# A change to a kernel

A Trainium2 kernel in Tile for eight cores. Each change is traced through the code before it is run; then its result is given, and at the end why.

## The inputs

From the reference program:

~~~python
D_MODEL = 1024
BATCH = 1
SEQ = 512
DEPTH = 1
DEC_BATCH = 1
DEC_SEQ = 256
PAST_LEN = 128
D_MIX = D_MODEL
D_ATT = D_MIX // 2
D_CONV = D_MIX - D_ATT
ATT_HEAD_DIM = 64
N_ATT_HEADS = D_ATT // (2 * ATT_HEAD_DIM)
N_MAPS = 2 * N_ATT_HEADS
V_HEAD_DIM = 2 * ATT_HEAD_DIM
CONV_WIDTH = 3
D_IN = 3 * D_ATT + 3 * D_CONV
Q_BLOCK = 128
NUM_BUCKETS = 32
MAX_DISTANCE = 128
N_GROUPS = 4
EXPERTS_PER_GROUP = 4
N_EXPERTS = N_GROUPS * EXPERTS_PER_GROUP
TOP_K_IN_GROUP = 2
D_EXPERT = 256
PLE_DIM = 256
EPS = 1e-6
kernel_name = "hymba_diffattn_shortconv_hmoe_encoder"
_drawn_inputs = setup_float32
def setup_float32(seed: int = 0) -> dict:
    key = jax.random.key(0)
    ks = jax.random.split(key, 26)
    f32 = jnp.float32
    nrm = lambda k, shape, s: jax.random.normal(k, shape, f32) * s
    gain = lambda k, shape: 1.0 + 0.02 * jax.random.normal(k, shape, f32)
    return {
        "x_prompt": nrm(ks[0], (BATCH, SEQ, D_MODEL), 1.0),
        "x_sample": nrm(ks[1], (DEC_BATCH, DEC_SEQ, D_MODEL), 1.0),
        "p_prompt": nrm(ks[2], (DEPTH, BATCH, SEQ, PLE_DIM), 1.0),
        "p_sample": nrm(ks[3], (DEPTH, DEC_BATCH, DEC_SEQ, PLE_DIM), 1.0),
        "norm_mix": gain(ks[4], (DEPTH, D_MODEL)),
        "w_in": nrm(ks[5], (DEPTH, D_MODEL, D_IN), D_MODEL ** -0.5),
        "q_norm": gain(ks[6], (DEPTH, ATT_HEAD_DIM)),
        "k_norm": gain(ks[7], (DEPTH, ATT_HEAD_DIM)),
        "lambda_q1": nrm(ks[8], (DEPTH, ATT_HEAD_DIM), 0.1),
        "lambda_k1": nrm(ks[9], (DEPTH, ATT_HEAD_DIM), 0.1),
        "lambda_q2": nrm(ks[10], (DEPTH, ATT_HEAD_DIM), 0.1),
        "lambda_k2": nrm(ks[11], (DEPTH, ATT_HEAD_DIM), 0.1),
        "attn_sub_norm": gain(ks[12], (DEPTH, V_HEAD_DIM)),
        "conv_w": nrm(ks[13], (DEPTH, CONV_WIDTH, D_CONV), CONV_WIDTH ** -0.5),
        "w_out": nrm(ks[14], (DEPTH, D_MIX, D_MODEL), D_MIX ** -0.5),
        "rel_bias": nrm(ks[15], (NUM_BUCKETS, N_MAPS), 0.1),
        "norm_ffn": gain(ks[16], (DEPTH, D_MODEL)),
        "w_group": nrm(ks[17], (DEPTH, D_MODEL, N_GROUPS), D_MODEL ** -0.5),
        "b_group": nrm(ks[18], (DEPTH, N_GROUPS), 0.01),
        "w_erouter": nrm(ks[19], (DEPTH, D_MODEL, N_EXPERTS), D_MODEL ** -0.5),
        "b_erouter": nrm(ks[20], (DEPTH, N_EXPERTS), 0.01),
        "w_gate_up": nrm(ks[21], (DEPTH, N_EXPERTS, D_MODEL, 2 * D_EXPERT), D_MODEL ** -0.5),
        "w_down": nrm(ks[22], (DEPTH, N_EXPERTS, D_EXPERT, D_MODEL), D_EXPERT ** -0.5),
        "w_ple_proj": nrm(ks[23], (DEPTH, PLE_DIM, D_MODEL), PLE_DIM ** -0.5),
        "w_ple_gate": nrm(ks[24], (DEPTH, D_MODEL, D_MODEL), D_MODEL ** -0.5),
        "ple_norm": gain(ks[25], (DEPTH, D_MODEL)),
    }
def setup_float32(seed=0):
    import zlib
    import numpy as np
    out = dict(_drawn_inputs(seed))
    spreads = {}
    factors = {'q_norm': 3.594,
     'k_norm': 2.901,
     'lambda_k1': 8.0,
     'lambda_q2': 8.0,
     'attn_sub_norm': 4.706,
     'norm_ffn': 2.847,
     'b_group': 6.245,
     'b_erouter': 5.25,
     'ple_norm': 7.369}
    for name, (base, spread) in spreads.items():
        noise = np.random.default_rng([zlib.crc32(name.encode()), seed]).standard_normal(out[name].shape)
        drawn = base * np.exp(spread * noise) if base else spread * noise
        out[name] = __import__('jax').numpy.asarray(drawn.astype(out[name].dtype))
    for name, factor in factors.items():
        out[name] = (out[name] * factor).astype(out[name].dtype)
    return out
def setup_inputs():
    return {k: jnp.asarray(v).astype(jnp.bfloat16) for k, v in setup_float32(0).items()}
~~~

## The kernel

This version passes the check below. Parts that the changes do not touch are left out, as marked.

~~~python
import numpy as np
import ml_dtypes
from concourse import mybir, bass
from concourse.libnrt import get_dma_mask_from_physical, logical_to_physical_core_id, PhysicalAddress
from concourse.kernels.custom_comms.operand import DstId, remote_transfer
F32 = mybir.dt.float32
BF = mybir.dt.bfloat16
FR = mybir.dt.float32r
I32 = mybir.dt.int32
ALU = mybir.AluOpType
ACT = mybir.ActivationFunctionType
AX = mybir.AxisListType
GROUP = [list(range(8))]
EPS = 1e-6
SUBSCALE = 1.0 - (0.8 - 0.6 * 1.0)
CAP = 128
CORES = ("core_a", "core_b", "hbm")
PAIRS = ("core_a", "core_b")
def input_shard_spec():
    return {
        "conv_w": (None, None, PAIRS),
        "rel_bias": (None, PAIRS),
        "w_gate_up": (None, CORES, None, None),
        "w_down": (None, CORES, None, None),
    }
def _bucket_onehot():
    rel = np.arange(-512, 512)
    n = np.abs(rel)
    b = np.where(n < 8, n, 8)
    for i, th in enumerate([8, 12, 16, 23, 32, 46, 64, 91]):
        b = np.where(n >= th, 8 + i, b)
    b = b + np.where(rel > 0, 16, 0)
    m = np.zeros((32, 1024), np.float32)
    m[b, np.arange(1024)] = 1.0
    return m.astype(ml_dtypes.bfloat16)
def _consts():
    ident = np.eye(128)
    anti = np.eye(128)[::-1]
    blk = np.kron(np.eye(2), np.ones((64, 64))) / 64.0
    full = np.ones((128, 128)) / 128.0
    tri = np.triu(np.ones((128, 128)), 1)
    ones = np.ones((128, 128))
    iota1 = np.tile(np.arange(1, 129)[None, :], (128, 1))
    return np.concatenate([ident, anti, blk, full, tri, ones, iota1], axis=1).astype(ml_dtypes.bfloat16)
def p2p(tc, cc, sem, plan, post=None):
    for arm in tc.SwitchCoreId([mybir.EngineType.Pool], n=128):
        me = arm.logical % 8
        base = arm.logical - me
        ps = arm.pa.phys
        jobs = []
        for dr, dst, src, ne in plan(me):
            pd = logical_to_physical_core_id(base + dr, arm.node_id_4, trn_type="TRN2")
            jobs.append((get_dma_mask_from_physical(ps, pd), pd, dst, src, ne))
        jobs.sort(key=lambda j: bin(j[0]).count("1"))
        narrow = 0xFFFF
        for j in jobs:
            narrow &= j[0]
        taken, tr = 0, []
        for mask, pd, dst, src, ne in jobs:
            es = [e for e in range(16) if (mask & ~taken) >> e & 1]
            if mask == 0xFFFF and narrow != 0xFFFF:
                es.sort(key=lambda e: narrow >> e & 1)
            assert len(es) >= ne
            m = sum(1 << e for e in es[:ne])
            taken |= m
            pa = PhysicalAddress.from_phys(pd)
            tr.append(remote_transfer(dst_ids=[DstId(rid=pa.rid, pnc=pa.pnc)], dma_engine_mask=m,
                                      remote_sem=sem.sem, src=src, dst=dst))
        cc.remote_dma_fused(tr)
        if post:
            post(me)
def kernel(tc, ins, outs):
# ... lines 73 to 79 left out
    td = nc.dram_tensor("bias_line", [2, 1280], BF)
# ... lines 81 to 88 left out
    ):
        epst = W.tile([128, 1], F32, name="epst")
        nc.vector.memset(epst[:], EPS)
        warm = W.tile([128, 2], F32, name="warm")
        nc.vector.memset(warm[:], 1.0)
        def table(func):
            nc.scalar.activation(out=warm[:, 1:2], in_=warm[:, 0:1], func=func)
        def rsq(out, v, eps=True):
            if eps:
                nc.scalar.activation(out=out, in_=v, func=ACT.Sqrt, bias=epst[:v.shape[0], :], scale=1.0)
            else:
                nc.scalar.activation(out=out, in_=v, func=ACT.Sqrt)
            nc.vector.reciprocal(out, out)
        def acc(name="acc"):
            return PS.tile([128, 512], F32, tag="acc", bufs=4, name=name)
        def tpt(name="tpt"):
            return PS.tile([128, 1024], BF, tag="tpt", bufs=2, name=name)
        def small(name="small"):
            return PS.tile([128, 512], F32, tag="small", bufs=1, name=name)
        kvr = B.tile([128, 2, 768], BF, name="kvr")
        ora = B.tile([128, 4, 192], BF, name="ora")
        orc = B.tile([128, 4, 192], BF, name="orc")
        hall = B.tile([96, 2, 8, 512], BF, name="hall")
        call = B.tile([96, 8, 4], BF, name="call")
        prcv = B.tile([96, 2, 8, 512], BF, name="prcv")
        fall = hall
        xp, xs = ins["x_prompt"], ins["x_sample"]
        gd = nc.gpsimd
        xt = B.tile([128, 3, 1024], BF, name="xt")
        xh = B.tile([2, 1024], BF, name="xh")
        cst = W.tile([128, 7 * 128], BF, name="cst")
        gmix = W.tile([128, 8], BF, name="gmix")
        win = W.tile([128, 6, 8, 128], BF, name="win")
        Q, K, V, BG, CG, XC = range(6)
        wv = ins["w_in"][0].rearrange("(k q) n -> q k n", q=128)
        halo = W.tile([128, 2], F32, name="halo")
        wg = W.tile([128, 8, 1024], BF, name="wg")
# ... lines 126 to 146 left out
        rb = W.tile([32, 2], BF, name="rb")
        qg = W.tile([128, 1], BF, name="qg")
        kg = W.tile([128, 1], BF, name="kg")
        sg = W.tile([128, 1], BF, name="sg")
        cw = W.tile([128, 3], BF, name="cw")
        lams = W.tile([128, 4, 64], BF, name="lams")
# ... lines 153 to 161 left out
        ident = cst[:, 0:128]
# ... lines 163 to 168 left out
        wout = W.tile([128, 8, 1024], BF, name="wout")
        xres = B.tile([96, 1024], BF, name="xres")
        pe_in = B.tile([96, 256], BF, name="pe_in")
        wproj = W.tile([128, 2, 1024], BF, name="wproj")
        gple = W.tile([96, 1024], BF, name="gple")
        gfb = W.tile([128, 8], BF, name="gfb")
        gT = W.tile([128, 8], F32, name="gT")
        wr = W.tile([128, 8, 24], BF, name="wr")
        wrf = W.tile([128, 8, 24], F32, name="wrf")
        gwr = W.tile([128, 2, 8, 24], BF, name="gwr")
        brb = W.tile([96, 20], BF, name="brb")
        brep = W.tile([96, 24], F32, name="brep")
        wgu = W.tile([128, 2, 8, 512], BF, name="wgu")
        wd = W.tile([128, 2, 2, 1024], BF, name="wd")
# ... lines 183 to 186 left out
        def load_mid():
            gd.tensor_copy(xres[0:1, 0:1], kvr[0:1, 0, 0:1])
            nc.sync.dma_start(out=xres[0:64, :], in_=xp[0, bass.ds(own * 64, 64), :])
            nc.sync.dma_start(out=xres[64:96, :], in_=xs[0, bass.ds(own * 32, 32), :])
            nc.sync.dma_start(out=pe_in[0:64, :], in_=ins["p_prompt"][0, 0, bass.ds(own * 64, 64), :])
            nc.sync.dma_start(out=pe_in[64:96, :], in_=ins["p_sample"][0, 0, bass.ds(own * 32, 32), :])
            nc.sync.dma_start(out=wproj[:], in_=ins["w_ple_proj"][0].rearrange("(k q) n -> q k n", q=128))
            for e in range(2):
                gv = ins["w_gate_up"][0, e].rearrange("(k q) n -> q k n", q=128)
                for hh in range(2):
                    nc.sync.dma_start(out=wgu[:, e, 4 * hh:4 * hh + 4], in_=gv[:, 4 * hh:4 * hh + 4])
                nc.sync.dma_start(out=wd[:, e], in_=ins["w_down"][0, e].rearrange("(k q) n -> q k n", q=128))
        def load_late():
            gd.tensor_copy(wg[0:1, 0, 0:1], call[0:1, 0, 0:1])
            wg_v = ins["w_ple_gate"][0].rearrange("(k q) n -> q k n", q=128)
            for k in range(0, 8, 2):
                nc.sync.dma_start(out=wg[:, k:k + 2], in_=wg_v[:, k:k + 2])
        def load_small():
            for w_ in (gple, wr[:, 0], gfb, brb):
                gd.tensor_copy(w_[0:1, 0:1], kvr[0:1, 0, 0:1])
            gd.memset(wr[:, :, 4:8], 0.0)
            gd.memset(brep[:], -3.0e38)
            with nc.allow_non_contiguous_dma(reason="router"):
                gd.dma_start(out=gfb[:], in_=ins["norm_ffn"][0].rearrange("(k q) -> q k", q=128))
                gd.dma_start(out=wr[:, :, 0:4], in_=ins["w_group"][0].rearrange("(k q) n -> q k n", q=128))
                gd.dma_start(out=wr[:, :, 8:24], in_=ins["w_erouter"][0].rearrange("(k q) n -> q k n", q=128))
            gd.dma_start(out=brb[:, 0:4], in_=ins["b_group"][0:1, :].to_broadcast([96, 4]))
            gd.dma_start(out=brb[:, 4:20], in_=ins["b_erouter"][0:1, :].to_broadcast([96, 16]))
            gd.dma_start(out=gple[:], in_=ins["ple_norm"][0:1, :].to_broadcast([96, 1024]))
        def router_weights():
            gd.tensor_copy(gT[:], gfb[:])
            gd.tensor_copy(brep[:, 0:4], brb[:, 0:4])
            gd.tensor_copy(brep[:, 8:24], brb[:, 4:20])
            gd.tensor_tensor(out=wrf[:], in0=wr[:], in1=gT[:].unsqueeze(2).to_broadcast([128, 8, 24]), op=ALU.mult)
            gd.tensor_copy(gwr[:, 0], wrf[:])
            gd.tensor_tensor(out=gwr[:, 1], in0=wrf[:], in1=gwr[:, 0], op=ALU.subtract)
        with tc.collective(replica_groups=GROUP, shared_outs=[kvr[:], ora[:], orc[:], hall[:], call[:], prcv[:]],
                           sems=10) as cc, tc.manual_schedule(engines={mybir.EngineType.PE, mybir.EngineType.Activation, mybir.EngineType.DVE, mybir.EngineType.SP}):
            gm32 = B.tile([128, 8], F32, name="gm32")
            zt = TP.tile([128, 768], BF, name="zt", tag="full", bufs=1)
            nc.vector.memset(zt[:, 0:512], 0.0)
            hhl = B.tile([128, 2, 8, 386], BF, name="hhl")
            ms = B.tile([128, 4], F32, name="ms")
            rr = B.tile([128, 4], F32, name="rr")
            id32 = W.tile([128, 128], F32, name="id32")
            nc.gpsimd.tensor_copy(id32[:], ident)
            bcol = W.tile([128, 4], F32, name="bcol")
            gcols = B.tile([128, 3], F32, name="gcols")
            cw32 = B.tile([128, 3], F32, name="cw32")
# ... lines 236 to 245 left out
            def square(j):
                junk = TP.tile([128, 1024], BF, name="junk", bufs=1)
                if j < 3:
                    nc.scalar.activation(out=junk[:], in_=xt[:, j, :], func=ACT.Square, scale=1.0 / 32.0,
                                         accum_out=ms[:, j:j + 1])
                else:
                    nc.scalar.activation(out=junk[:2], in_=xh[:, :], func=ACT.Square, scale=1.0 / 32.0,
                                         accum_out=ms[:2, 3:4])
            def proj(o_, blk_, n, k0, k1):
                for k in range(k0, k1):
                    for l in range(2):
                        nc.tensor.matmul(o_[:, 0:n], lhsT=win[:, blk_, k, :], rhs=hhl[:, l, k, 0:n],
                                         start=k == 0 and l == 0, stop=k == 7 and l == 1)
            def xpose(k):
                t = tpt() if k % 2 else PS.tile([128, 1024], BF, tag="acc", bufs=4, name="tpa")
                for j in range(3):
                    nc.tensor.transpose(t[:, 128 * j:128 * j + 128], xt[:, j, 128 * k:128 * k + 128], ident)
                nc.scalar.activation(out=hhl[:, 0, k, 0:384], in_=t[:, 0:384], func=ACT.Copy, scale=gm32[:, k:k + 1])
                nc.vector.scalar_tensor_tensor(out=hhl[:, 1, k, 0:384], in0=t[:, 0:384], scalar=gm32[:, k:k + 1],
                                               in1=hhl[:, 0, k, 0:384], op0=ALU.mult, op1=ALU.subtract)
            def xpose_halo():
                t = tpt()
                for k in range(8):
                    nc.tensor.transpose(t[:, 2 * k:2 * k + 2], xh[:, 128 * k:128 * k + 128], ident[:2, :2])
                hf = TP.tile([128, 8, 2], F32, name="hf", bufs=1)
                nc.vector.tensor_tensor(out=hf[:], in0=t[:, 0:16].rearrange("q (k n) -> q k n", k=8),
                                        in1=gm32[:].unsqueeze(2).to_broadcast([128, 8, 2]), op=ALU.mult)
                nc.vector.tensor_copy(hhl[:, 0, :, 384:386], hf[:])
                nc.vector.tensor_tensor(out=hhl[:, 1, :, 384:386], in0=hf[:], in1=hhl[:, 0, :, 384:386],
                                        op=ALU.subtract)
            def sq_of(src, n=384):
                sq = TP.tile([128, 384], F32, name="sq")
                nc.scalar.activation(out=sq[:, 0:n], in_=src, func=ACT.Square)
                return sq
            def tok_sums(sq, col, w, nj=3):
                m_ = small()
                for j in range(nj):
                    nc.tensor.matmul(m_[:, w * j:w * j + w], lhsT=sq[:, 128 * j:128 * j + 128], rhs=bcol[:, col:col + w],
                                     start=True, stop=True)
                return m_
            def qk_scale(m_):
                y = TP.tile([128, 6], F32, name="y6")
                nc.vector.tensor_tensor(out=y[:], in0=m_[:, 0:6], in1=e6[:].rearrange("q j m -> q (j m)"), op=ALU.add)
                rsq(y[:], y[:], False)
                return y
# ... lines 291 to 303 left out
            def gained(src, gcol, n=384):
                g_ = TP.tile([128, 384], F32, name="gd_")
                nc.scalar.activation(out=g_[:, 0:n], in_=src, func=ACT.Copy, scale=gcol)
                return g_
            def normed(src, sp, hi, lo):
                full = TP.tile([128, 384], F32, name="full", bufs=1)
                nc.vector.tensor_tensor(out=full[:], in0=src[:], in1=sp[:, 0:384], op=ALU.mult)
                nc.scalar.activation(out=hi, in_=full[:], func=ACT.Copy)
                nc.vector.tensor_tensor(out=lo, in0=full[:], in1=hi, op=ALU.subtract)
            wm = PS.tile([128, 512], F32, tag="otp", bufs=1, name="wm")
# ... lines 314 to 325 left out
            kvo = B.tile([128, 2, 768], BF, name="kvo")
            BT = ((0, 512), (512, 1024), (1024, 1280))
            e6 = B.tile([128, 3, 2], F32, name="e6")
            def bias_line(i_):
                c0, c1 = BT[i_]
                tp_ = acc("bt") if i_ == 2 else PS.tile([128, 512], F32, tag="tpt", bufs=2, name="bt")
                nc.tensor.matmul(tp_[0:2, 0:c1 - c0], lhsT=rb[:], rhs=oh[:, c0:c1], start=True, stop=True)
                if i_ == 0:
                    nc.scalar.activation(out=tline[:, c0:c1], in_=tp_[0:2, 0:c1 - c0], func=ACT.Copy)
                else:
                    nc.vector.tensor_copy(tline[:, c0:c1], tp_[0:2, 0:c1 - c0])
# ... lines 337 to 356 left out
            def vproj(j):
                for k in range(8):
                    for l in range(2):
                        nc.tensor.matmul(vp[:, 128 * j:128 * j + 128], lhsT=hhl[:, l, k, 128 * j:128 * j + 128],
                                         rhs=win[:, V, k, :], start=k == 0 and l == 0, stop=k == 7 and l == 1)
# ... lines 362 to 370 left out
            vf = TP.tile([128, 384], F32, name="vf", tag="full", bufs=1)
# ... lines 372 to 376 left out
            toep = B.tile([128, 2, 896], BF, name="toep")
# ... lines 378 to 388 left out
            qn = B.tile([128, 2, 384], BF, name="qn")
            normed(qg_, qsp, qn[:, 0], qn[:, 1])
            proj(cp_, CG, 386, 2, 8)
            osa = B.tile([128, 4, 2, 96], BF, name="osa")
            osc = B.tile([128, 4, 2, 96], BF, name="osc")
# ... lines 394 to 396 left out
            wm_ = PS.tile([128, 512], F32, tag="otp", bufs=1, name="wm0")
            for _ in range(4):
                nc.tensor.matmul(wm_[:], lhsT=ident, rhs=cst[:, 0:512], start=True, stop=True)
            rb_ = B.tile([128, 386], F32, name="rb_")
            nc.scalar.activation(out=rb_[:], in_=rbp[:, 0:386], func=ACT.Copy)
            csb = B.tile([128, 386], F32, name="csb")
            gd.tensor_tensor(out=csb[:], in0=rb_[:], in1=rb_[:], op=ALU.mult)
            lam = B.tile([128, 4], F32, name="lam")
            lj = B.tile([128, 2, 64], F32, name="lj")
# ... lines 406 to 411 left out
            otp = PS.tile([128, 512], F32, tag="otp", bufs=1, name="otp")
# ... lines 413 to 428 left out
            def soft(j, scs):
                n = 512 if j < 2 else 256
                pr = []
                sums = TP.tile([128, 4], F32, name="sums")
                for m in range(2):
                    nmx = TP.tile([128, 1], F32, name="nmx", bufs=4)
                    nc.vector.tensor_reduce(out=nmx[:], in_=scs[m][:, 0:n], axis=AX.X, op=ALU.max, negate=True)
                    pt_ = TP.tile([128, 512], F32, name=f"pt{m}", bufs=3 - m)
                    nc.scalar.activation(out=pt_[:, 0:n], in_=scs[m][:, 0:n], func=ACT.Exp, bias=nmx[:], scale=1.0,
                                         accum_out=sums[:, m:m + 1])
                    pr.append(pt_)
                return pr, sums
            def mixed(j, pr, sums):
                n = 512 if j < 2 else 256
                nc.vector.reciprocal(sums[:, 2:4], sums[:, 0:2])
                nc.vector.scalar_tensor_tensor(out=sums[:, 3:4], in0=sums[:, 0:1], scalar=sums[:, 3:4],
                                               in1=lam[:, 2:3], op0=ALU.mult, op1=ALU.mult)
                dg = TP.tile([128, 128], F32, name="dg", bufs=3)
                nc.scalar.activation(out=dg[:], in_=id32[:], func=ACT.Copy, scale=sums[:, 2:3])
                nc.vector.scalar_tensor_tensor(out=pr[0][:, 0:n], in0=pr[1][:, 0:n], scalar=sums[:, 3:4],
                                               in1=pr[0][:, 0:n], op0=ALU.mult, op1=ALU.add)
                return pr[0], dg
            def trans_mm(j, aa, dg):
                nk = 4 if j < 2 else 2
                at = PS.tile([128, 512], F32, tag="tpt", bufs=2, name="at") if j < 2 else small("at")
                for k in range(nk):
                    nc.tensor.matmul(at[:, 128 * k:128 * k + 128], lhsT=aa[:, 128 * k:128 * k + 128], rhs=dg[:],
                                     start=True, stop=True)
                return at
            def trans_hi(j, at):
                n = 512 if j < 2 else 256
                ats = TP.tile([128, 2, 512], BF, name="ats", bufs=3)
                nc.scalar.activation(out=ats[:, 0, 0:n], in_=at[:, 0:n], func=ACT.Copy)
                return ats
            def trans_lo(j, at, ats):
                n = 512 if j < 2 else 256
                nc.vector.tensor_tensor(out=ats[:, 1, 0:n], in0=at[:, 0:n], in1=ats[:, 0, 0:n], op=ALU.subtract)
            def pv(j, ats):
                nk = 4 if j < 2 else 2
                for k in range(nk):
                    src = kvo if k < nk // 2 else kvr
                    vt = 384 + (128 * (k % (nk // 2)) if j < 2 else 256)
                    for i_, (a_, b_) in enumerate(((0, 0), (0, 1), (1, 0))):
                        nc.tensor.matmul(otp[:, 128 * j:128 * j + 128], lhsT=src[:, a_, vt:vt + 128],
                                         rhs=ats[:, b_, 128 * k:128 * k + 128], start=k == 0 and i_ == 0,
                                         stop=k == nk - 1 and i_ == 2)
            SEGS = ((0, 256, 0, 64), (256, 128, 64, 32))
            onf = B.tile([128, 4, 96], F32, name="onf")
# ... lines 477 to 485 left out
            yp = B.tile([128, 388], F32, name="yp")
            ypv = bass.AP(tensor=yp[:].tensor, offset=yp[:].offset, ap=[yp[:].ap[0], [258, 2], [1, 1]])
            yh = B.tile([128, 2, 1], F32, name="yh")
# ... lines 489 to 501 left out
            ca = B.tile([128, 386], F32, name="ca")
            cb = B.tile([128, 386], F32, name="cb")
# ... lines 504 to 515 left out
            cnf = B.tile([128, 4, 96], F32, name="cnf")
# ... lines 517 to 521 left out
            trans_lo(2, at2, t2)
            nc.scalar.activation(out=osc[:, :, 0, :], in_=cnf[:], func=ACT.Copy)
            table(ACT.Sqrt)
            nc.vector.tensor_tensor(out=osc[:, :, 1, :], in0=cnf[:], in1=osc[:, :, 0, :], op=ALU.subtract)
# ... lines 526 to 530 left out
            pv(2, t2)
            osq = sq_of(otp[:, 0:384])
            om = tok_sums(osq, 2, 1)
            oy = TP.tile([128, 3], F32, name="oy")
            rsq(oy[:], om[:, 0:3])
            og = gained(otp[:, 0:384], gcols[:, 2:3])
            xps = [acc("xo0"), acc("xo1")]
            def outproj(hh, a, src, first, last, qs=range(4)):
                cs = slice(512 * hh, 512 * hh + 512)
                if first:
                    nc.tensor.matmul(xps[hh][:96, :], lhsT=ident[:96, :96], rhs=xres[:, cs], start=True, stop=False)
                for q in qs:
                    for l in range(2):
                        nc.tensor.matmul(xps[hh][:96, :], lhsT=src[:, q, 96 * l:96 * l + 96],
                                         rhs=wout[:, 4 * a + q, cs], start=False, stop=last and q == 3 and l == 1)
            outproj(0, 1, orc, True, False, (0,))
# ... lines 547 to 556 left out
            router_weights()
            outproj(0, 1, orc, False, False, (1, 2, 3))
            pT = B.tile([128, 2, 96], BF, name="pT")
            t = tpt()
            for k in range(2):
                nc.tensor.transpose(t[:, 96 * k:96 * k + 96], pe_in[:, 128 * k:128 * k + 128], ident[:96, :96])
            nc.vector.tensor_copy(pT[:], t[:, 0:192].rearrange("q (k n) -> q k n", k=2))
            outproj(1, 1, orc, True, False)
            eh = B.tile([96, 1024], F32, name="eh")
            es_ = B.tile([96, 4], F32, name="es_")
            ep = []
            for hh in range(2):
                e_ = acc("ep")
                for k in range(2):
                    nc.tensor.matmul(e_[:96, :], lhsT=pT[:, k, :], rhs=wproj[:, k, 512 * hh:512 * hh + 512],
                                     start=k == 0, stop=k == 1)
                junk = TP.tile([128, 1024], BF, name="junk", bufs=1)
                nc.scalar.activation(out=junk[:96, 0:512], in_=e_[:96, :], func=ACT.Square, scale=1.0 / 32.0,
                                     accum_out=es_[:, hh:hh + 1])
                ep.append(e_)
            nc.vector.tensor_tensor(out=es_[:, 2:3], in0=es_[:, 0:1], in1=es_[:, 1:2], op=ALU.add)
            rsq(es_[:, 3:4], es_[:, 2:3])
            nc.vector.tensor_scalar(out=es_[:, 3:4], in0=es_[:, 3:4], scalar1=0.5, scalar2=None, op0=ALU.mult)
            x1h = B.tile([96, 1024], BF, name="x1h")
            x1l = B.tile([96, 1024], BF, name="x1l")
            fin = B.tile([96, 2, 512], BF, name="fin")
            comb = B.tile([96, 8, 4], BF, name="comb")
            nc.vector.memset(comb[:, :, 3:4], 0.0)
            st = B.tile([96, 8], F32, name="st")
            x1T = B.tile([128, 2, 2, 4, 96], BF, name="x1T")
            rt = B.tile([96, 32], F32, name="rt")
            t1 = B.tile([96, 8], F32, name="t1")
            t2 = B.tile([96, 8], F32, name="t2")
            for t_ in (t1, t2):
                nc.vector.memset(t_[:], 1.0e38)
            def filler(n, name):
                wm_ = small(name)
                for _ in range(n):
                    nc.tensor.matmul(wm_[:], lhsT=ident, rhs=cst[:, 0:512], start=True, stop=True)
            def spare(hh):
                sem = cc.sems[2 if hh == 0 else 8]
                inc = cc.remote_dma_broadcast_einops(hall[:, hh], x1h[:, 512 * hh:512 * hh + 512], remote_sem=sem,
                                                     repeat="R p f -> S p R f")
                cc.wait_inc(sem, inc, acquire=[hall[:, hh]])
            def square_x1(hh):
                junk = TP.tile([128, 1024], BF, name="junk", bufs=1)
                nc.scalar.activation(out=junk[:96, 0:512], in_=xps[hh][:96, :], func=ACT.Square, scale=1.0 / 32.0,
                                     accum_out=st[:, hh:hh + 1])
            def half_T(hh, l, src, t):
                for k in range(4):
                    c = 512 * hh + 128 * k
                    nc.tensor.transpose(t[:, 384 * l + 96 * k:384 * l + 96 * k + 96], src[:, c:c + 128],
                                        ident[:96, :96])
            def evac_hi(hh, t):
                nc.scalar.activation(out=x1T[:, hh, 0], in_=t[:, 0:384].rearrange("q (k n) -> q k n", k=4), func=ACT.Copy)
            def evac_lo(hh, t):
                nc.vector.tensor_copy(x1T[:, hh, 1], t[:, 384:768].rearrange("q (k n) -> q k n", k=4))
            lp = PS.tile([128, 512], F32, tag="otp", bufs=1, name="lp")
            def logits(hh, a_):
                for b_ in range(2 - a_):
                    for k in range(4):
                        nc.tensor.matmul(lp[:96, 0:24], lhsT=x1T[:, hh, a_, k, :], rhs=gwr[:, b_, 4 * hh + k, :],
                                         start=hh == 0 and a_ + b_ + k == 0, stop=hh == 1 and a_ == 1 and k == 3)
# ... lines 620 to 631 left out
            half_T(0, 1, x1l, tl0)
            nc.scalar.activation(out=x1h[:, 512:1024], in_=xps[1][:96, :], func=ACT.Copy)
            spare(1)
            evac_lo(0, tl0)
            nc.vector.tensor_tensor(out=x1l[:, 512:1024], in0=xps[1][:96, :], in1=x1h[:, 512:1024], op=ALU.subtract)
            logits(0, 0)
            th1 = tpt()
            half_T(1, 0, x1h, th1)
            evac_hi(1, th1)
            square_x1(1)
            nc.scalar.activation(out=st[:, 2:3], in_=st[:, 1:2], func=ACT.Sqrt, bias=st[:, 4:5], scale=1.0)
            logits(0, 1)
            tl1 = tpt()
            half_T(1, 1, x1l, tl1)
            evac_lo(1, tl1)
            nc.vector.reciprocal(st[:, 3:4], st[:, 2:3])
            logits(1, 0)
            logits(1, 1)
            table(ACT.Exp)
            filler(13, "wm1")
            nc.vector.tensor_copy(comb[:, :, 2:3], st[:, 3:4].unsqueeze(1).to_broadcast([96, 8, 1]))
            lg = B.tile([96, 24], F32, name="lg")
            nc.vector.scalar_tensor_tensor(out=lg[:], in0=lp[:96, 0:24], scalar=st[:, 3:4], in1=brep[:], op0=ALU.mult,
                                           op1=ALU.add)
            nc.vector.tensor_reduce(out=t1[:, 0:1], in_=lg[:, 0:8], axis=AX.X, op=ALU.max)
            g8 = rt[:, 0:8]
            nc.vector.match_replace(out=g8, in_to_replace=t1[:], in_values=lg[:, 0:8], imm_value=3.0e38)
            nc.vector.tensor_scalar(out=rt[:, 8:9], in0=t1[:, 0:1], scalar1=-1.0, scalar2=None, op0=ALU.mult)
            nc.vector.tensor_scalar(out=rt[:, 0:4], in0=g8[:, 0:4], scalar1=2.0e38, scalar2=-3.0e38, op0=ALU.is_lt,
                                    op1=ALU.mult)
            gexp = B.tile([96, 4], F32, name="gexp")
            nc.scalar.activation(out=gexp[:], in_=lg[:, 0:4], func=ACT.Exp, bias=rt[:, 8:9], scale=1.0,
                                 accum_out=rt[:, 9:10])
            el = B.tile([96, 16], F32, name="el")
            nc.vector.tensor_tensor(out=el[:].rearrange("q (g j) -> q g j", g=4),
                                    in0=lg[:, 8:24].rearrange("q (g j) -> q g j", g=4),
                                    in1=rt[:, 0:4].unsqueeze(2).to_broadcast([96, 4, 4]), op=ALU.add)
            m8 = rt[:, 16:24]
            nc.vector.max(out=m8, in_=el[:])
            nc.vector.tensor_copy(t2[:, 0:2], m8[:, 0:2])
            nc.vector.tensor_scalar(out=rt[:, 10:11], in0=m8[:, 0:1], scalar1=-1.0, scalar2=None, op0=ALU.mult)
            e16 = B.tile([96, 16], F32, name="e16")
            sel = B.tile([96, 16], F32, name="sel")
            nc.scalar.activation(out=e16[:], in_=el[:], func=ACT.Exp, bias=rt[:, 10:11], scale=1.0)
            nc.vector.match_replace(out=sel[:], in_to_replace=t2[:], in_values=el[:], imm_value=3.0e38)
            nc.vector.reciprocal(rt[:, 11:12], rt[:, 9:10])
            nc.vector.scalar_tensor_tensor(out=e16[:], in0=sel[:], scalar=2.0e38, in1=e16[:], op0=ALU.is_ge,
                                           op1=ALU.mult, accum_out=rt[:, 12:13])
            nc.vector.reciprocal(rt[:, 13:14], rt[:, 12:13])
            nc.vector.tensor_scalar(out=comb[:, :, 0:2], in0=e16[:].rearrange("q (w e) -> q w e", w=8), scalar1=rt[:, 13:14], scalar2=rt[:, 11:12], op0=ALU.mult,
                                    op1=ALU.mult)
# ... lines 683 to 686 left out
            for hh in range(2):
                nc.vector.scalar_tensor_tensor(out=eh[:, 512 * hh:512 * hh + 512], in0=ep[hh][:96, :],
                                               scalar=es_[:, 3:4], in1=gple[:, 512 * hh:512 * hh + 512],
                                               op0=ALU.mult, op1=ALU.mult)
            mk = B.tile([96, 8, 2], BF, name="mk")
            nc.vector.tensor_scalar(out=mk[:], in0=call[:, :, 0:2], scalar1=0.0, scalar2=None, op0=ALU.is_gt)
            c32 = B.tile([96, 8, 4], F32, name="c32")
            nc.vector.tensor_copy(c32[:], call[:])
            pp = PS.tile([128, 512], F32, tag="otp", bufs=1, name="pp")
            ppv = pp[:96, 0:16].rearrange("q (r e) -> q r e", r=8)
            nc.tensor.matmul(pp[:96, 0:16], lhsT=tri[:96, :96], rhs=mk[:].rearrange("q r e -> q (r e)"), start=True,
                             stop=False)
            for r in range(7):
                nc.tensor.matmul(ppv[:, r + 1:8, :], lhsT=ones[:96, :96],
                                 rhs=mk[:, r:r + 1, :].to_broadcast([96, 7 - r, 2]), start=False, stop=r == 6)
            pos1 = B.tile([96, 16], F32, name="pos1")
            nc.vector.scalar_tensor_tensor(out=pos1[:], in0=pp[:96, 0:16], scalar=1.0,
                                           in1=mk[:].rearrange("q r e -> q (r e)"), op0=ALU.add, op1=ALU.mult)
            cnt = B.tile([1, 2], F32, name="cnt")
            cnti = B.tile([1, 1], I32, name="cnti")
            def count():
                cntp = small("cntp")
                for r in range(8):
                    nc.tensor.matmul(cntp[0:1, 0:2], lhsT=ones[:96, 0:1], rhs=mk[:, r, :], start=r == 0, stop=r == 7)
                nc.vector.tensor_reduce(out=cnt[:, 0:1], in_=cntp[0:1, 0:2], axis=AX.X, op=ALU.max)
                nc.vector.tensor_copy(cnti[:], cnt[:, 0:1])
# ... lines 713 to 718 left out
            def moe_round(rnd):
                if rnd == 0:
                    pos = pos1
                else:
                    pos = TP.tile([96, 16], F32, name="posr")
# ... lines 724 to 733 left out
                for r in range(8):
                    for k in range(8):
                        nc.tensor.matmul(gp[k // 2][:, 256 * (k % 2):256 * (k % 2) + 256],
                                         lhsT=hall[:, k // 4, r, 128 * (k % 4):128 * (k % 4) + 128],
                                         rhs=pg[:, r].rearrange("q e c -> q (e c)"), start=r == 0 and k % 2 == 0,
                                         stop=r == 7 and k % 2 == 1)
                for r in range(8):
                    for e in range(2):
# ... lines 742 to 744 left out
                for k in range(8):
                    src = gp[k // 2][:, 256 * (k % 2):256 * (k % 2) + 256]
                    if k // 2 % 2:
                        nc.vector.tensor_scalar(out=xg[:, k, :], in0=src, scalar1=gT[:, k:k + 1], scalar2=None,
                                                op0=ALU.mult)
                    else:
                        nc.scalar.activation(out=xg[:, k, :], in_=src, func=ACT.Copy, scale=gT[:, k:k + 1])
                acs = []
                for e in range(2):
# ... lines 754 to 758 left out
                    th = TP.tile([128, 256], F32, name="th", tag="ats", bufs=3)
# ... lines 760 to 762 left out
                    ac = TP.tile([128, 256], BF, name="ac")
# ... lines 764 to 776 left out
                for hh in range(2):
                    for e in range(2):
# ... lines 779 to 784 left out
                        else:
                            nc.scalar.activation(out=ysb[:, e, 512 * hh:512 * hh + 512], in_=y_[:], func=ACT.Copy)
            def scatter(rnd, hh):
                for r in range(8):
                    o_ = acc("so")
                    for e in range(2):
                        nc.tensor.matmul(o_[:96, :], lhsT=ptw[:, e, r, :], rhs=ysb[:, e, 512 * hh:512 * hh + 512],
                                         start=e == 0, stop=e == 1)
                    if rnd:
                        nc.vector.tensor_tensor(out=psend[:, hh, r], in0=o_[:96, :], in1=psend[:, hh, r], op=ALU.add)
                    elif r % 2:
                        nc.vector.tensor_copy(psend[:, hh, r], o_[:96, :])
                    else:
                        nc.scalar.activation(out=psend[:, hh, r], in_=o_[:96, :], func=ACT.Copy)
            x2b = TP.tile([96, 1024], BF, name="x2b", tag="junk", bufs=1)
            x2T = x1T[:].rearrange("q a b k n -> q (a b) k n")
            def send(hh):
                sem = cc.sems[4 if hh == 0 else 7]
                inc = cc.remote_dma_broadcast_einops(prcv[:, hh], psend[:, hh], remote_sem=sem,
                                                     rearrange="R p S f -> S p R f")
                cc.wait_inc(sem, inc, acquire=[prcv[:, hh]])
            o0 = outs[0][0].rearrange("(u w t) d -> t w u d", u=2, w=4)
            o1 = outs[1][0].rearrange("(u w t) d -> t w u d", u=2, w=4)
            def finish():
                sm = [PS.tile([128, 512], F32, tag=t_, bufs=1, name="sum") for t_ in ("otp", "small")]
                zz = [acc("z0"), acc("z1")]
                for hh in range(2):
                    for i_, src in enumerate((x1h, x1l)):
                        nc.tensor.matmul(sm[hh][:96, :], lhsT=ident[:96, :96], rhs=src[:, 512 * hh:512 * hh + 512],
                                         start=i_ == 0, stop=False)
                def total(hh):
                    cs = slice(512 * hh, 512 * hh + 512)
                    for r in range(8):
                        nc.tensor.matmul(sm[hh][:96, :], lhsT=ident[:96, :96], rhs=prcv[:, hh, r], start=False,
                                         stop=r == 7)
                    nc.scalar.activation(out=x2b[:, cs], in_=sm[hh][:96, :], func=ACT.Copy)
                def turn(hh):
                    t = tpt()
                    for k in range(4):
                        nc.tensor.transpose(t[:, 96 * k:96 * k + 96],
                                            x2b[:, 512 * hh + 128 * k:512 * hh + 128 * k + 128], ident[:96, :96])
                    nc.vector.tensor_copy(x2T[:, hh], t[:, 0:384].rearrange("q (k n) -> q k n", k=4))
                def gate(h_, hh):
                    for k in range(4):
                        nc.tensor.matmul(zz[h_][:96, :], lhsT=x2T[:, hh, k, :],
                                         rhs=wg[:, 4 * hh + k, 512 * h_:512 * h_ + 512], start=hh == 0 and k == 0,
                                         stop=hh == 1 and k == 3)
                total(0)
                turn(0)
                gate(0, 0)
                total(1)
                gate(1, 0)
                turn(1)
                gate(0, 1)
                gate(1, 1)
                for hh in range(2):
                    cs = slice(512 * hh, 512 * hh + 512)
                    th2 = TP.tile([96, 512], F32, name="th2", tag="pt1")
                    nc.scalar.activation(out=th2[:], in_=zz[hh][:96, :], func=ACT.Tanh, scale=0.5)
                    nc.vector.scalar_tensor_tensor(out=th2[:], in0=th2[:], scalar=1.0, in1=eh[:, cs], op0=ALU.add,
                                                   op1=ALU.mult)
                    nc.vector.tensor_tensor(out=fin[:, hh], in0=th2[:], in1=sm[hh][:96, :], op=ALU.add)
                    sem = cc.sems[5 if hh == 0 else 9]
                    p2p(tc, cc, sem, lambda r: [(0, fall[:, hh, r], fin[:, hh], 16 if r < 4 else 8)],
                        post=lambda r: cc.wait_inc(sem, 96, acquire=[fall[:, hh]]) if r == 0 else None)
                for hh in range(2):
                    fv = fall[:, hh].rearrange("t (w u) d -> t w u d", u=2)
                    for u in range(2):
                        nc.sync.dma_start(out=o0[:, :, u, 512 * hh:512 * hh + 512], in_=fv[0:64, :, u, :])
                        nc.scalar.dma_start(out=o1[:, :, u, 512 * hh:512 * hh + 512], in_=fv[64:96, :, u, :])
# ... lines 855 to 872 left out
~~~

## The check

Each version is built for the chip and then run in the instruction-level simulator with its race detector on. The run must end, and the outputs must be finite and agree with the reference within bounds. A version can fail by a data race, a semaphore race, a deadlock, NaN or inf, wrong values, a read of memory that it has not written, or a refusal by the build. The simulator fills memory that was never written with NaN and refuses most reads of bytes that still belong to an earlier tile. Tile gives a tile its slot at its first write; tiles of one tag take their slots in the order in which the code first writes them, while other ready work may be reordered; a deadlock over slots is found when the kernel is built.

## Change 1, to the kernel above

~~~diff
--- before.py
+++ after.py
@@ -99,6 +99,8 @@
             else:
                 nc.scalar.activation(out=out, in_=v, func=ACT.Sqrt)
             nc.vector.reciprocal(out, out)
+        def rsqp(out, v, c=EPS):
+            gd.tensor_scalar(out=out, in0=v, scalar1=c, scalar2=-0.5, op0=ALU.add, op1=ALU.pow)
         def acc(name="acc"):
             return PS.tile([128, 512], F32, tag="acc", bufs=4, name=name)
         def tpt(name="tpt"):
@@ -521,7 +523,6 @@
             trans_lo(1, at1, t1)
             trans_lo(2, at2, t2)
             nc.scalar.activation(out=osc[:, :, 0, :], in_=cnf[:], func=ACT.Copy)
-            table(ACT.Sqrt)
             nc.vector.tensor_tensor(out=osc[:, :, 1, :], in0=cnf[:], in1=osc[:, :, 0, :], op=ALU.subtract)
             oc_v = osc[:].rearrange("q w a t -> q w (a t)")
             p2p(tc, cc, cc.sems[6], lambda r: [(2 * q + r % 2, orc[:, r // 2, :], oc_v[:, q, :], 4) for q in range(4)])
@@ -532,7 +533,9 @@
             osq = sq_of(otp[:, 0:384])
             om = tok_sums(osq, 2, 1)
             oy = TP.tile([128, 3], F32, name="oy")
-            rsq(oy[:], om[:, 0:3])
+            oy1 = TP.tile([128, 3], F32, name="oy1")
+            nc.vector.tensor_copy(oy1[:], om[:, 0:3])
+            rsqp(oy[:], oy1[:])
             og = gained(otp[:, 0:384], gcols[:, 2:3])
             xps = [acc("xo0"), acc("xo1")]
             def outproj(hh, a, src, first, last, qs=range(4)):
@@ -562,21 +565,7 @@
                 nc.tensor.transpose(t[:, 96 * k:96 * k + 96], pe_in[:, 128 * k:128 * k + 128], ident[:96, :96])
             nc.vector.tensor_copy(pT[:], t[:, 0:192].rearrange("q (k n) -> q k n", k=2))
             outproj(1, 1, orc, True, False)
-            eh = B.tile([96, 1024], F32, name="eh")
-            es_ = B.tile([96, 4], F32, name="es_")
-            ep = []
-            for hh in range(2):
-                e_ = acc("ep")
-                for k in range(2):
-                    nc.tensor.matmul(e_[:96, :], lhsT=pT[:, k, :], rhs=wproj[:, k, 512 * hh:512 * hh + 512],
-                                     start=k == 0, stop=k == 1)
-                junk = TP.tile([128, 1024], BF, name="junk", bufs=1)
-                nc.scalar.activation(out=junk[:96, 0:512], in_=e_[:96, :], func=ACT.Square, scale=1.0 / 32.0,
-                                     accum_out=es_[:, hh:hh + 1])
-                ep.append(e_)
-            nc.vector.tensor_tensor(out=es_[:, 2:3], in0=es_[:, 0:1], in1=es_[:, 1:2], op=ALU.add)
-            rsq(es_[:, 3:4], es_[:, 2:3])
-            nc.vector.tensor_scalar(out=es_[:, 3:4], in0=es_[:, 3:4], scalar1=0.5, scalar2=None, op0=ALU.mult)
+            x1f = xt[:96].rearrange("q j n -> q (j n)")[:, 0:2048].bitcast(F32)
             x1h = B.tile([96, 1024], BF, name="x1h")
             x1l = B.tile([96, 1024], BF, name="x1l")
             fin = B.tile([96, 2, 512], BF, name="fin")
@@ -639,16 +628,23 @@
             half_T(1, 0, x1h, th1)
             evac_hi(1, th1)
             square_x1(1)
-            nc.scalar.activation(out=st[:, 2:3], in_=st[:, 1:2], func=ACT.Sqrt, bias=st[:, 4:5], scale=1.0)
             logits(0, 1)
             tl1 = tpt()
             half_T(1, 1, x1l, tl1)
             evac_lo(1, tl1)
-            nc.vector.reciprocal(st[:, 3:4], st[:, 2:3])
+            rsqp(st[:, 3:4], st[:, 1:2], st[:, 4:5])
             logits(1, 0)
             logits(1, 1)
-            table(ACT.Exp)
-            filler(13, "wm1")
+            eh = B.tile([96, 1024], F32, name="eh")
+            es_ = B.tile([96, 4], F32, name="es_")
+            ep = []
+            for hh in range(2):
+                e_ = acc("ep")
+                for k in range(2):
+                    nc.tensor.matmul(e_[:96, :], lhsT=pT[:, k, :], rhs=wproj[:, k, 512 * hh:512 * hh + 512],
+                                     start=k == 0, stop=k == 1)
+                ep.append(e_)
+            filler(12, "wm1")
             nc.vector.tensor_copy(comb[:, :, 2:3], st[:, 3:4].unsqueeze(1).to_broadcast([96, 8, 1]))
             lg = B.tile([96, 24], F32, name="lg")
             nc.vector.scalar_tensor_tensor(out=lg[:], in0=lp[:96, 0:24], scalar=st[:, 3:4], in1=brep[:], op0=ALU.mult,
@@ -673,6 +669,11 @@
             e16 = B.tile([96, 16], F32, name="e16")
             sel = B.tile([96, 16], F32, name="sel")
             nc.scalar.activation(out=e16[:], in_=el[:], func=ACT.Exp, bias=rt[:, 10:11], scale=1.0)
+            for hh in range(2):
+                junk = TP.tile([128, 1024], BF, name="junk", bufs=1)
+                nc.scalar.activation(out=junk[:96, 0:512], in_=ep[hh][:96, :], func=ACT.Square, scale=1.0 / 32.0,
+                                     accum_out=es_[:, hh:hh + 1])
+                nc.scalar.activation(out=eh[:, 512 * hh:512 * hh + 512], in_=ep[hh][:96, :], func=ACT.Copy)
             nc.vector.match_replace(out=sel[:], in_to_replace=t2[:], in_values=el[:], imm_value=3.0e38)
             nc.vector.reciprocal(rt[:, 11:12], rt[:, 9:10])
             nc.vector.scalar_tensor_tensor(out=e16[:], in0=sel[:], scalar=2.0e38, in1=e16[:], op0=ALU.is_ge,
@@ -684,10 +685,6 @@
                                                  rearrange="R p (S e) -> S p R e")
             cc.wait_inc(cc.sems[3], inc, acquire=[call[:]])
             load_late()
-            for hh in range(2):
-                nc.vector.scalar_tensor_tensor(out=eh[:, 512 * hh:512 * hh + 512], in0=ep[hh][:96, :],
-                                               scalar=es_[:, 3:4], in1=gple[:, 512 * hh:512 * hh + 512],
-                                               op0=ALU.mult, op1=ALU.mult)
             mk = B.tile([96, 8, 2], BF, name="mk")
             nc.vector.tensor_scalar(out=mk[:], in0=call[:, :, 0:2], scalar1=0.0, scalar2=None, op0=ALU.is_gt)
             c32 = B.tile([96, 8, 4], F32, name="c32")
@@ -742,6 +739,12 @@
                         nc.vector.tensor_scalar(out=pw[:, r, e, :], in0=iota1[:96, :],
                                                 scalar1=pos[:, 2 * r + e:2 * r + e + 1],
                                                 scalar2=c32[:, r, e:e + 1], op0=ALU.is_equal, op1=ALU.mult)
+                if rnd == 0:
+                    nc.vector.tensor_tensor(out=es_[:, 2:3], in0=es_[:, 0:1], in1=es_[:, 1:2], op=ALU.add)
+                    rsqp(es_[:, 3:4], es_[:, 2:3])
+                    gd.tensor_scalar(out=eh[:], in0=eh[:], scalar1=es_[:, 3:4], scalar2=0.5, op0=ALU.mult, op1=ALU.mult)
+                    gd.tensor_tensor(out=eh[:], in0=eh[:], in1=gple[:], op=ALU.mult)
+                    gd.tensor_tensor(out=x1f, in0=x1h[:], in1=x1l[:], op=ALU.add)
                 for k in range(8):
                     src = gp[k // 2][:, 256 * (k % 2):256 * (k % 2) + 256]
                     if k // 2 % 2:
@@ -796,7 +799,6 @@
                         nc.vector.tensor_copy(psend[:, hh, r], o_[:96, :])
                     else:
                         nc.scalar.activation(out=psend[:, hh, r], in_=o_[:96, :], func=ACT.Copy)
-            x2b = TP.tile([96, 1024], BF, name="x2b", tag="junk", bufs=1)
             x2T = x1T[:].rearrange("q a b k n -> q (a b) k n")
             def send(hh):
                 sem = cc.sems[4 if hh == 0 else 7]
@@ -806,35 +808,40 @@
             o0 = outs[0][0].rearrange("(u w t) d -> t w u d", u=2, w=4)
             o1 = outs[1][0].rearrange("(u w t) d -> t w u d", u=2, w=4)
             def finish():
-                sm = [PS.tile([128, 512], F32, tag=t_, bufs=1, name="sum") for t_ in ("otp", "small")]
+                tt = [PS.tile([128, 512], F32, tag=t_, bufs=1, name="sumT") for t_ in ("otp", "small")]
                 zz = [acc("z0"), acc("z1")]
+                x2 = win[:96, 0:2].rearrange("q b k n -> q (b k n)").bitcast(F32)
                 for hh in range(2):
-                    for i_, src in enumerate((x1h, x1l)):
-                        nc.tensor.matmul(sm[hh][:96, :], lhsT=ident[:96, :96], rhs=src[:, 512 * hh:512 * hh + 512],
-                                         start=i_ == 0, stop=False)
+                    for k in range(4):
+                        for i_, src in enumerate((x1h, x1l)):
+                            nc.tensor.matmul(tt[hh][:, 96 * k:96 * k + 96],
+                                             lhsT=src[:, 512 * hh + 128 * k:512 * hh + 128 * k + 128],
+                                             rhs=ident[:96, :96], start=k + i_ == 0, stop=False)
                 def total(hh):
                     cs = slice(512 * hh, 512 * hh + 512)
-                    for r in range(8):
-                        nc.tensor.matmul(sm[hh][:96, :], lhsT=ident[:96, :96], rhs=prcv[:, hh, r], start=False,
-                                         stop=r == 7)
-                    nc.scalar.activation(out=x2b[:, cs], in_=sm[hh][:96, :], func=ACT.Copy)
-                def turn(hh):
-                    t = tpt()
                     for k in range(4):
-                        nc.tensor.transpose(t[:, 96 * k:96 * k + 96],
-                                            x2b[:, 512 * hh + 128 * k:512 * hh + 128 * k + 128], ident[:96, :96])
-                    nc.vector.tensor_copy(x2T[:, hh], t[:, 0:384].rearrange("q (k n) -> q k n", k=4))
+                        for r in range(8):
+                            nc.tensor.matmul(tt[hh][:, 96 * k:96 * k + 96], lhsT=prcv[:, hh, r, 128 * k:128 * k + 128],
+                                             rhs=ident[:96, :96], start=False, stop=k == 3 and r == 7)
+                    for k in (0, 2):
+                        nc.scalar.activation(out=x2T[:, hh, k:k + 2],
+                                             in_=tt[hh][:, 96 * k:96 * k + 192].rearrange("q (k n) -> q k n", k=2),
+                                             func=ACT.Copy)
+                    for r in range(3):
+                        gd.tensor_tensor(out=x1f[:, cs], in0=x1f[:, cs], in1=prcv[:, hh, r], op=ALU.add)
+                    nc.vector.tensor_tensor(out=x2[:, cs], in0=prcv[:, hh, 3], in1=prcv[:, hh, 4], op=ALU.add)
+                    for r in range(5, 8):
+                        nc.vector.tensor_tensor(out=x2[:, cs], in0=x2[:, cs], in1=prcv[:, hh, r], op=ALU.add)
+                    nc.vector.tensor_tensor(out=x2[:, cs], in0=x2[:, cs], in1=x1f[:, cs], op=ALU.add)
                 def gate(h_, hh):
                     for k in range(4):
                         nc.tensor.matmul(zz[h_][:96, :], lhsT=x2T[:, hh, k, :],
                                          rhs=wg[:, 4 * hh + k, 512 * h_:512 * h_ + 512], start=hh == 0 and k == 0,
                                          stop=hh == 1 and k == 3)
                 total(0)
-                turn(0)
                 gate(0, 0)
                 total(1)
                 gate(1, 0)
-                turn(1)
                 gate(0, 1)
                 gate(1, 1)
                 for hh in range(2):
@@ -843,7 +850,7 @@
                     nc.scalar.activation(out=th2[:], in_=zz[hh][:96, :], func=ACT.Tanh, scale=0.5)
                     nc.vector.scalar_tensor_tensor(out=th2[:], in0=th2[:], scalar=1.0, in1=eh[:, cs], op0=ALU.add,
                                                    op1=ALU.mult)
-                    nc.vector.tensor_tensor(out=fin[:, hh], in0=th2[:], in1=sm[hh][:96, :], op=ALU.add)
+                    nc.vector.tensor_tensor(out=fin[:, hh], in0=th2[:], in1=x2[:, cs], op=ALU.add)
                     sem = cc.sems[5 if hh == 0 else 9]
                     p2p(tc, cc, sem, lambda r: [(0, fall[:, hh, r], fin[:, hh], 16 if r < 4 else 8)],
                         post=lambda r: cc.wait_inc(sem, 96, acquire=[fall[:, hh]]) if r == 0 else None)
~~~

### Trace

1. Hunks in order.
 - `rsqp`: new Pool `tensor_scalar`, add then pow -0.5.
 - `table(ACT.Sqrt)` before the `osc` low half goes.
 - `oy`: `om[:, 0:3]` (PSUM, tag small) is copied to the new `oy1` [128,3], then `rsqp`.
 - The `eh`/`es_`/`ep` block leaves its place; `x1f` is a view of `xt`.
 - `st[:, 3:4]` is made by `rsqp`; the `ep` matmuls move after `logits(1, 1)`; the filler falls from 13 to 12 and `table(ACT.Exp)` goes.
 - Squares and copies of `ep` follow `e16`; the DVE `eh` scaling goes.
 - `moe_round`, rnd 0: `es_` sum, `rsqp`, two Pool ops on `eh`, one Pool op filling `x1f`.
 - `x2b` goes. `finish` holds transposed sums `tt` (tags otp, small), `x2` as a view of `win`, and Pool and DVE sums.
 - `fin` adds `x2` instead of `sm`.

2. Operand memory of `rsqp`: does Pool touch PSUM? The Trainium skill's PSUM page says that GpSimd cannot access it.
 - The first call reads `oy1[:]`, after `nc.vector.tensor_copy(oy1[:], om[:, 0:3])`.
 - The second reads `st[:, 1:2]` and `st[:, 4:5]`; the third reads `es_[:, 2:3]`. All are SBUF.
 - The `eh` and `x1f` Pool ops also have SBUF operands only, since ACT copies `ep` into `eh` first. No PSUM operand reaches Pool.

3. Arithmetic of `rsqp`.
 - (v + c)^-0.5 equals the reciprocal of Sqrt(v + c). For `oy`, c is 1e-6, the value in `epst`.
 - For `st`, c is the pointer column 4, the same column that the removed Sqrt took as bias. Its writer lies in the omitted stretch 620-631, before the removed read and so before the new one.
 - For `es_`, the sum of two accumulated squares with scale 1/32 is the mean over 1024, and c is EPS.
 - One pointer plus one immediate raises no matching-dtype question. Whether Pool implements pow is something the Trainium skill does not say; the op is an ordinary two-stage tensor_scalar. All bases are positive, so no NaN comes from it.

4. Activation tables: can removing `table(...)` leave a wrong set active?
 - `table` only runs a dummy activation. The skill's ScalarE page says that a back-end pass puts a load before each activation that needs one.
 - Exp, Square, Copy and Tanh remain after the removed calls; only load timing changes.

5. Moved `ep`: tag acc has four slots.
 - `xo0`, `xo1` occupy two and `ep`, `ep` the other two; first-write order stays xo0, xo1, ep, ep.
 - The PE writes `ep` after `logits(1, 1)`; `pT` and `wproj` are already written and not printed as reused.
 - ACT reads `ep[hh]` after the `e16` Exp. That Exp needs `el`, hence `lp`, whose matmuls precede `ep` on the PE. The filler uses tag small, not acc.
 - The next printed `acc` users come later, in the mixture; their slots free once ACT has copied `ep`, and ACT waits on nothing of theirs. The wait graph has no cycle.

6. `junk` has bufs=1. In the loop, hh=0 writes junk, then hh=1 requests another; both are ACT writes without a later reader, and Tile makes the second wait for the slot. The earlier tenant is `square_x1(1)`, also an ACT write without a later reader. `x2b`, formerly on that tag, has no remaining printed user.

7. `eh` values.
 - ACT writes columns 0:512 and 512:1024; `es_` columns 0 and 1 come from `accum_out`.
 - In rnd 0 DVE writes column 2, Pool column 3, then Pool multiplies `eh` by column 3 and 0.5, then by `gple`. This is the old product e·rstd·0.5·gple.
 - Tile tracks each cross-engine edge. Later rounds skip the block because of `if rnd == 0`, so nothing is scaled twice.

8. View `x1f`: `xt[:96]` flattens to 3072 bf16; 0:2048 is 4096 bytes, or 1024 fp32.
 - `xt` is read by `square` and `xpose` long before. The first write is `gd.tensor_tensor(out=x1f, in0=x1h[:], in1=x1l[:], ...)`, which covers all 1024 columns.
 - The view stays on the same tile, so WAR is tracked. Accumulation in `finish` therefore never meets NaN.

9. View `x2`: `win[:96, 0:2]` is 2·8·128 = 2048 bf16, again 1024 fp32, over blocks Q and K. Their printed readers are projections finished earlier. Each half is first written as `prcv` 3 + 4 before it is read. Whether an omitted line reuses `win` or `xt` is not visible.

10. PSUM accumulation in `tt[hh]`.
 - Output [128, 96] per k: columns 0:96, 96:192, 192:288, 288:384, inside one 512-column bank. `lhsT` is [96,128], `rhs` [96,96], which yields the transpose.
 - First trip k=0, i_=0: `start` is True and clears the whole bank's bits. k=0, i_=1 adds.
 - k=1, i_=0: does `start=False` add stale data? The bits of 96:192 were cleared and nothing has written them, so it overwrites; i_=1 adds. k=3 goes the same way.
 - No second start occurs, so partial sums survive, and `total` adds eight terms per k, ending at k=3, r=7.
 - The two hh are in different tags, hence different banks.

11. Readout.
 - ACT copies columns 0:192 and 192:384 into `x2T[:, hh, 0:2]` and `[:, hh, 2:4]`, each [128,2,96]. The shape of `x2T` is [128,4,4,96], so hh 0 and 1 keep the slots that `gate` reads.
 - ACT follows the PE by dependency, so no bank is touched by two engines at once. The bf16 rounding of x2 before the gate is unchanged.

12. Sum on SBUF.
 - Pool adds r = 0, 1, 2 to x1f; DVE adds 3+4, then 5, 6, 7, then x1f. Each r appears once, and x1h + x1l once.
 - Old `sm` held the same ten terms in fp32; `fin` takes fp32 `x2`. Agreement is to rounding.
 - All inputs start at partition 0, so no quadrant mismatch arises on DVE.

13. Are Pool and DVE reads of `prcv` ordered after remote arrival? `cc.wait_inc(sem, inc, acquire=[prcv[:, hh]])` acquires the bytes per half, and `total(hh)` reads only its half. The new readers hang on that acquire as the PE reads do.

14. Can new Pool work sit behind a remote wait that needs it?
 - `oy`'s rsqp may stand behind the `orc` wait; every core sends `orc` first.
 - `st`'s rsqp may stand behind the hall waits; `spare(0)` and `spare(1)` precede it and do not read `st`.
 - The x1f adds may stand behind semaphores 4 and 7; those sends come from the mixture and need no x1f sum. Core 0's wait for `fall[:, 0]` needs other cores' `fin[:, 0]`, not core 0's half 1. No cycle between cores appears.

15. Space: `oy1` adds 12 bytes per buffer, padded to 32, and the larger new names are views. The growth is negligible.

16. Forecast: no fault follows from the printed lines. The riskiest new access is the interleaved accumulation in `tt`, closed by `start=k + i_ == 0` clearing the bank once. Residual doubt lies in pow on Pool and in the widening bitcasts.

Verdict before the run: it passes the check (chance of passing: 80 in 100).

### Result

The version was refused by the build.

~~~text
AssertionError: tensor_scalar on nc.gpsimd: op0=add and op1=pow must each be one of bypass, add, subtract, mult, max, min, is_equal, is_gt, is_ge, is_le, is_lt, the Pool engine's TENSOR_SCALAR op set (neuron-cc: NCC_IXCG966 "Instruction engine check failed (Pool)"; a bit-vector op pair is a Vector-engine-only form there, NCC_IBIR766). not_equal and the bit-vector ops run on nc.vector.tensor_scalar; divide, pow, mod and abs_max on neither engine's tensor_scalar
~~~

## Trying a fix

The message refuses `tensor_scalar on nc.gpsimd` with `op0=add and op1=pow`. `add` is in the Pool set that it lists and `pow` is not; it adds that `pow` runs on neither engine's tensor_scalar, so moving the instruction to `nc.vector` cures nothing. The change set this off with the body of the new helper `rsqp`. All three callers, for `oy`, `st[:, 3:4]` and `es_[:, 3:4]`, share it, so the first call traced stops the build and the other two would meet the same refusal. A repair has to supply (v + c)^-0.5 from legal operations, with c either EPS or the column `st[:, 4:5]`. The unchanged `rsq` shows the form: a ScalarE Sqrt whose bias is a column, then the VectorE reciprocal. Mending the helper covers all callers and leaves the moved blocks and `finish` as changed.

~~~diff
--- before.py
+++ after.py
@@ -100,6 +100,7 @@
                 nc.scalar.activation(out=out, in_=v, func=ACT.Sqrt)
             nc.vector.reciprocal(out, out)
-        def rsqp(out, v, c=EPS):
-            gd.tensor_scalar(out=out, in0=v, scalar1=c, scalar2=-0.5, op0=ALU.add, op1=ALU.pow)
+        def rsqp(out, v, c=None):
+            nc.scalar.activation(out=out, in_=v, func=ACT.Sqrt, bias=epst[:v.shape[0], :] if c is None else c, scale=1.0)
+            nc.vector.reciprocal(out, out)
         def acc(name="acc"):
             return PS.tile([128, 512], F32, tag="acc", bufs=4, name=name)
~~~

No `pow` is left in the printed code, and the other new Pool operations use only add and mult. The three calls read SBUF columns written earlier in program order, and `epst` supplies the bias where no column is given. Two instructions replace one at each call, with no new tile. Sqrt shares ScalarE with Exp and Copy again, which costs table loads and no values. The risk is a second fault that the refusal hid: the bitcast views `x1f` and `x2`, or the accumulation in `tt`. Chance of passing: 80 in 100.

The patched version passed the check.

The pass bears out the cause and shows that the refusal hid no second fault; no chip ran the patched version. The patch cures the fault for the check, in the helper that all three calls share. It gives up the inverse root on Pool and brings Sqrt back to ScalarE, while the rest of the change stays. The copy into `oy1` is no longer needed, since ScalarE can read `om` in PSUM.

## Why change 1 failed

The deciding rule comes from the message alone: a Pool tensor_scalar is bound to a fixed set of ops, and a power is outside it, whatever its operands. Before the change the printed code formed its inverse roots from a ScalarE `Sqrt` and a `nc.vector.reciprocal`, and its printed Pool arithmetic kept to multiply and subtract.

On a chip. The build refuses this version, so no program exists and nothing reaches a chip.

The trace in hindsight. Step 3 went wrong. It reached the exact place, asked whether Pool implements pow, and then passed over the question with "the op is an ordinary two-stage tensor_scalar" and with positive bases that give no NaN. Legality on the engine was replaced by a check of the arithmetic. Step 2 tested only for PSUM operands, and step 16 left pow as "Residual doubt" under a forecast of a pass.

The printed code gave a warning, though no proof: every printed Pool `tensor_tensor` uses only `mult`, `subtract` or `add`, the kernel made each printed inverse root from `Sqrt` and a reciprocal, and the new line was the only printed use of `ALU.pow`.

Step 14 also gave waits a holding role: it put the `oy` and `st` work behind the `orc` and hall waits. By default `cc.wait_inc` executes nothing and holds no engine, so the call itself cannot hold Pool work; this core's later accesses to the acquired buffers wait. The adds into `x1f` in `finish` do wait, because they read the acquired `prcv`. The step's conclusion of no cycle is unaffected.

The patched version keeps the views `x1f` and `x2` and the accumulation in `tt`, and it passes, so the other doubts of step 16 hid no fault that the check finds.

To carry over. When a change moves a computation to a `tensor_scalar`, on Pool or on VectorE, check op0 and op1 against that engine's op set, before the values; an op that appears nowhere else in the passing kernel stays an open risk.
